# A change to a kernel

A Trainium2 kernel in raw Bass. Each change is traced through the code before it is run; then its result is given, and at the end why.

## The inputs

From the reference program:

~~~python
D_MODEL = 1024
BATCH = 1
SEQ = 512
DEPTH = 2
N_MIXERS = 2
N_POOL_LAYERS = (DEPTH + 1) // 2
N_ATTN_LAYERS = DEPTH // 2
POOL_WINDOWS = (2, 4, 8, 16)
N_POOL_GROUPS = len(POOL_WINDOWS)
POOL_GC = D_MODEL // N_POOL_GROUPS
HEAD_DIM = 64
N_HEADS = D_MODEL // HEAD_DIM
N_KV_HEADS = 4
N_GROUPS = N_HEADS // N_KV_HEADS
WINDOW = 128
BLOCK = 128
QKV_DIM = (N_HEADS + 2 * N_KV_HEADS) * HEAD_DIM
D_FF = 2816
CONV_W = 3
RMS_EPS = 1e-6
DEPTH_2 = 1
N_MIXERS_2 = 4
D_FF_2 = 4 * D_MODEL
CONV_KERNEL = 31
SHORT_CONV = 3
FOX_HEADS = 16
FOX_HEAD_DIM = D_MODEL // FOX_HEADS
Q_BLOCK = 128
GLA_HEADS = 4
GLA_DK = D_MODEL // 2
GLA_DV = D_MODEL
GLA_DK_HEAD = GLA_DK // GLA_HEADS
GLA_DV_HEAD = GLA_DV // GLA_HEADS
GLA_GATE_RANK = 16
GLA_TAU = 16.0
GLA_CHUNK = 64
_drawn_inputs = setup_inputs
def setup_inputs(seed=0):
    out = dict(first_inputs(seed))
    for name, value in second_inputs(seed + 1).items():
        if name != "x":
            out[name + "_2"] = value
    return out
def setup_inputs(seed=0):
    import zlib
    import numpy as np
    out = dict(_drawn_inputs(seed))
    spreads = {}
    factors = {'attn_b_qkv': 3.691,
     'attn_sinks': 3.156,
     'ffn_conv_b': 3.04,
     'a_b_in_2': 4.511,
     'a_ln_b_2': 5.132,
     'a_b_out_2': 3.093}
    for name, (base, spread) in spreads.items():
        noise = np.random.default_rng([zlib.crc32(name.encode()), seed]).standard_normal(out[name].shape)
        drawn = base * np.exp(spread * noise) if base else spread * noise
        out[name] = jnp.asarray(drawn.astype(out[name].dtype))
    for name, factor in factors.items():
        out[name] = (out[name] * factor).astype(out[name].dtype)
    return out
~~~

## The kernel

This version passes the check below. Parts that the changes do not touch are left out, as marked.

~~~python
from contextlib import ExitStack
import numpy as np
import concourse.bass as bass
from concourse import mybir
F32 = mybir.dt.float32
F32R = mybir.dt.float32r
ALU = mybir.AluOpType
ACT = mybir.ActivationFunctionType
AX_X = mybir.AxisListType.X
P = 128
D = 1024
T = 512
C = D // P
NBLK = T // P
EPS = 1e-6
WINDOWS = (2, 4, 8, 16)
PAD = max(WINDOWS)
HEADS, KV, HD = 16, 4, 64
REP = HEADS // KV
FF_PAIRS = 2816 // P
# ... lines 21 to 37 stand in the diff
LN_FILL = (1, 6, 11)
LN_UNITS = 3
BAND_BANKS = (4, 5, 6, 7, 2, 3, 4, 5)
KT = 8
MASKED = -1.0e30
OVERLAY = 17584
MIX_STEPS = 16
VEC_PARTS = [("pool_b", C), ("pool_scale", C), ("g_mix0", C), ("g_mix1", C), ("g_ffn0", C), ("g_ffn1", C),
             ("g_final", C), ("g_mix2", C), ("g_mlp2", C), ("b_qkv", 12), ("b_in", 2 * C), ("conv_b", C),
             ("ln_g", C), ("ln_b", C), ("b_out", C), ("sinks", HEADS), ("glu", 2 * FF_PAIRS * 8),
             ("conv_w", C * TAPS)]
VEC = {}
_at = 0
for _name, _n in VEC_PARTS:
    VEC[_name] = _at
    _at += _n
VEC_COLS = _at
CST_DIST, CST_INV, CST_ID = 0, 2 * P, 2 * P + PAD
# ... lines 56 to 69 left out
class Phase:
    def __init__(self, name, weights, units, tiles, unit, chain):
        self.name, self.weights, self.units, self.tiles = name, weights, units, tiles
        self.unit, self.chain = unit, chain
        self.end_chain = chain + (2 * units if name == "pool" else units)
def plan(w):
    phases, unit, chain = {}, 0, 0
    def add(name, weights, units, tiles):
        nonlocal unit, chain
        phases[name] = ph = Phase(name, weights, units, tiles, unit, chain)
        unit, chain = unit + units, ph.end_chain
    def add_mlp(kind, parts, per_part):
# ... lines 82 to 85 left out
        for what, q in order:
            if what == "up":
                add(f"{kind}_up{q}", w[f"{kind}_up{q}"], per_part * parts[q], C)
            else:
                add(f"{kind}_down{q}", w[f"{kind}_down{q}"], C, parts[q])
    add("pool", w["pool"], 4, 4)
    add_mlp("ffn0", FF_PARTS, 2)
    add("qkv", w["qkv"], 12, C)
    add("wo", w["wo"], C, C)
    add_mlp("ffn1", FF_PARTS, 2)
    add("ain", w["ain"], 2 * C, C)
    add("aout", w["aout"], C, C)
    add_mlp("mlp", MLP_PARTS, 1)
    return phases, unit, chain
def row(t, c):
    if isinstance(c, int):
        return t[:, c, :]
    return t[:, bass.ds(c, 1), :].rearrange("p o n -> p (o n)")
def col(t, e):
    return t[:, e:e + 1] if isinstance(e, int) else t[:, bass.ds(e, 1)]
def run(eng, step, n, peel_first=False, peel_last=False):
# ... lines 107 to 111 left out
    elif hi > lo:
        with eng.Fori(lo, hi) as i:
# ... lines 114 to 116 left out
def build(nc, xT, vec_in, cst_in, w_in, out):
    ph, UNITS, CHAINS = plan(w_in)
    order = list(ph.values())
    with ExitStack() as ctx:
        def sb(name, shape, dt=F32, scope=ctx):
            return scope.enter_context(nc.sbuf_tensor(name, shape, dt))
        def sem(name):
            return ctx.enter_context(nc.semaphore(name))
        whi = sb("whi", [P, SLOTS, KT * P], F32R)
        wlo = sb("wlo", [P, SLOTS, KT * P], F32R)
# ... lines 127 to 155 left out
        with ExitStack() as own:
            hv = sb("hv", [P, C, T], F32, own)
            hc = sb("hc", [P, HC, TAPS - 1 + T], F32, own)
            dg = sb("dg", [P, DIAGS, max(PE_TAPS) // SHIFTS, SHIFTS, GROUP], F32, own)
            tapped = sb("tapped", [P, PARTS, T], F32, own)
            shifted = sb("shifted", [P, 2, SHIFTS, max(PE_TAPS) - SHIFTS + T], F32, own)
# ... lines 162 to 170 left out
        q_scale = sb("q_scale", [P, C])
        r1 = sb("r1", [P, T])
        rms = sb("rms", [P, T])
        rinv = sb("rinv", [P, T])
        ssum = sb("ssum", [P, 2, T])
        sq = sb("sq", [P, 2, T])
        u = sb("u", [P, 4, 2 + T])
        tmp = sb("tmp", [P, 4, T])
        gate = sb("gate", [P, 2, T])
        prod = sb("prod", [P, 2, T])
        bank = [ctx.enter_context(nc.psum_tensor(f"bank{b}", [P, T], F32)) for b in range(8)]
        acc = bank[0:4]
        norm = bank[4:6]
        taps = bank[5]
        x_in = [sem(f"x_in{q}") for q in range(4)]
        head_loaded = sem("head_loaded")
        vec_loaded = sem("vec_loaded")
        cst_loaded = sem("cst_loaded")
# ... lines 189 to 194 stand in the diff
        xh_ready = sem("xh_ready")
        xl_ready = sem("xl_ready")
        sq_ready = sem("sq_ready")
        squared = sem("squared")
        pair_summed = sem("pair_summed")
        early_summed = sem("early_summed")
        all_summed = sem("all_summed")
        x_half = sem("x_half")
        ssum_ready = sem("ssum_ready")
        norm_done = sem("norm_done")
        rms_ready = sem("rms_ready")
        rinv_ready = sem("rinv_ready")
        near_steps = sem("near_steps")
        mix_steps = sem("mix_steps")
        mixed_act = sem("mixed_act")
        mixed_dve = sem("mixed_dve")
        mean_ready = sem("mean_ready")
        res_biased = sem("res_biased")
# ... lines 213 to 273 left out
        def wo_ends(j):
            return sum(wo_unit_end(i) for i in range(j + 1))
        def wait_wo_evicted(eng, j):
            if wo_unit_end(j):
                eng.wait_ge(acc_free, ph["wo"].chain + wo_ends(j))
            else:
                eng.wait_ge(wo_free, j + 1 - wo_ends(j))
# ... lines 281 to 284 left out
            return sq[:, c] if c < 2 else tmp[:, c - 2] if c < 6 else gate[:, c - 6]
        on = slice(PAD, PAD + P + PAD)
        NORMS = ["pool", "ffn0", "qkv", "ffn1", "ain", "mlp"]
        GAIN = {"pool": "g_mix0", "ffn0": "g_ffn0", "qkv": "g_mix1", "ffn1": "g_ffn1", "mlp": "g_mlp2"}
        X = {"ffn0": 0, "qkv": C, "ffn1": 2 * C, "ain": 4 * C, "mlp": 5 * C}
        SS = {"ffn0": 1, "qkv": 10, "ffn1": 19, "ain": 36, "mlp": 36 + 17}
        SQ = {"ffn0": 0, "qkv": 8, "ffn1": 16, "ain": 32, "mlp": 48}
        ND = {"ffn0": 0, "qkv": 1, "ffn1": 2, "ain": 3, "mlp": 5}
        RR = {"pool": 0, "ffn0": 1, "qkv": 2, "ffn1": 3, "ain": 4, "mlp": 7}
        pair0, act0 = {}, {}
        pairs = acts = 0
        for name in ph:
            kind, _, part = name.rpartition("_up")
            if kind.startswith("ffn"):
                pair0[name], act0[name] = pairs, acts
                pairs, acts = pairs + FF_PARTS[int(part)], acts + FF_PARTS[int(part)]
            elif kind == "mlp":
                act0[name] = acts
# ... lines 303 to 308 stand in the diff
        @block.sync
        def _(sp):
            def load(p, i, k):
                unit = p.unit + SLOTS * i + k
# ... lines 313 to 326 stand in the diff
                sp.wait_ge(lo_done, p.unit + e - SLOTS + 1)
                sp.dma_start(raw[:, e % SLOTS, :], p.weights[QKV_ORDER[e]]).then_inc(w_loaded[e % SLOTS], 16)
            def load_wo(p, e):
                kh, c = e // SLOTS, 2 * (e % SLOTS)
                sp.wait_ge(lo_done, p.unit + e - SLOTS + 1)
                sp.dma_start(raw[:, e % SLOTS, :].rearrange("p (c n) -> p c n", c=2),
                             p.weights[c:c + 2, :, 4 * kh * P:4 * (kh + 1) * P].rearrange("c p n -> p c n"))\
                    .then_inc(w_loaded[e % SLOTS], 16)
            def load_pairs():
                w, i = VEC["conv_w"], CST_ID
                for s in range(SHIFTS):
                    rows = slice(s * GROUP, (s + 1) * GROUP)
                    sp.dma_start(pair_id[rows, :], cst_in[0:GROUP, i:i + GROUP]).then_inc(pairs_loaded, 16)
                    for g in range(SHIFTS):
                        n = C * TAPS - s
                        sp.dma_start(pair_w[rows, g, 0:n], vec_in[g * GROUP:(g + 1) * GROUP, w + s:w + s + n])\
                            .then_inc(pairs_loaded, 16)
            def shift_hc(c):
                n = PE_TAPS[c] - SHIFTS + T
                sp.wait_ge(hc_ready, c + 2)
                if c >= 2:
                    sp.wait_ge(conv_done, c - 1)
                for g in range(SHIFTS):
                    for s in range(SHIFTS):
                        sp.dma_start(shifted[s * GROUP:(s + 1) * GROUP, c % 2, g, 0:n],
                                     hc[g * GROUP:(g + 1) * GROUP, c % HC, s:s + n]).then_inc(hc_shifted[c % 2], 16)
            def load_conv_stage():
                ain, aout = ph["ain"], ph["aout"]
                shifts = {2 * c + KT - 2: c for c in range(C)}
                for n in range(ain.units + aout.units):
                    p, e = (ain, n) if n < ain.units else (aout, n - ain.units)
# ... lines 358 to 360 left out
            for p in order:
                if p.name == "ffn0_up0":
                    sp.wait_ge(x_in[3], 16)
                if p.name == "pool":
                    load(p, 0, 0)
                    sp.dma_start(res[:, 0:2, 2 * P:T], xT[:, 0:2, 2 * P:T]).then_inc(x_in[0], 16)
# ... lines 367 to 374 left out
                elif p.name == "ain":
                    load_conv_stage()
                elif p.name != "aout":
                    run(sp, lambda i: [load(p, i, k) for k in range(SLOTS)], p.units // SLOTS)
            last = ph["mlp_down3"]
            for c in range(C):
                sp.wait_ge(acc_free, last.chain + c + 1)
                sp.dma_start(out[:, c, :], res[:, c, :]).then_inc(stored, 16)
            sp.wait_ge(stored, 16 * C)
        @block.gpsimd
        def _(pool):
            pool.wait_ge(setup, 1)
            pool.wait_ge(cst_loaded, 16)
            for g in range(2):
                pool.wait_ge(squared, 2 * g + 2)
                nc.gpsimd.tensor_tensor(square_of(2 * g), square_of(2 * g), square_of(2 * g + 1), ALU.add)\
                    .then_inc(early_summed, 1)
            pool.wait_ge(early_summed, 2)
            nc.gpsimd.tensor_tensor(square_of(0), square_of(0), square_of(2), ALU.add).then_inc(early_summed, 1)
            nc.gpsimd.tensor_copy(near[:, 0, PAD:PAD + P], ident).then_inc(near_steps, 1)
            for g in range(4):
                pool.wait_ge(near_steps, g + 2)
                nc.gpsimd.tensor_tensor(near[:, g + 1, on], near[:, g, on],
                                        near[:, g, PAD - (1 << g):2 * PAD + P - (1 << g)], ALU.add)\
                    .then_inc(near_steps, 1)
            def add_squares(name):
                per = 2 if name == "ain" else 1
                for n in range(per * C):
                    which = n % 2 if name == "ain" else 0
                    x = (prod if name == "ain" and n // 2 % 2 else sq)[:, n % 2, :]
                    pool.wait_ge(sq_ready, SQ[name] + n + 1)
                    pool.wait_ge(ssum_ready, SS[name] + n + 1)
                    nc.gpsimd.tensor_tensor(ssum[:, which, :], ssum[:, which, :], x, ALU.add)\
                        .then_inc(ssum_ready, 1)
            add_squares("ffn0")
            add_squares("qkv")
            for s in range(len(STEPS)):
                k0 = P if STEPS[s][1] == 0 else 0
                pool.wait_ge(den_steps, 2 * s + 2)
                a = prob[:, s % 3, :, k0:2 * P]
                nc.gpsimd.tensor_tensor(a, a, stat[:, 5, s, :].rearrange("p (i o) -> p i o", o=1)
                                        .broadcast_to([P, REP, 2 * P - k0]), ALU.mult).then_inc(p_scaled, 1)
            for m in range(2 * C):
                at = slice(m // C * 2 * P, (m // C + 1) * 2 * P)
                pool.wait_ge(sq_ready, SQ["ffn1"] + m + 1)
                pool.wait_ge(ssum_ready, SS["ffn1"] + m + 1)
                nc.gpsimd.tensor_tensor(ssum[:, 0, at], ssum[:, 0, at], sq[:, m % 2, at], ALU.add)\
                    .then_inc(ssum_ready, 1)
# ... lines 423 to 428 stand in the diff
                    a = tapped[:, made % PARTS, :] if k == 1 else prod[:, c % 2, :]
                    pool.wait_ge(tapped_ready, made + k + 1)
                    if k > 1:
                        pool.wait_ge(tapped_steps, adds)
                    nc.gpsimd.tensor_tensor(prod[:, c % 2, :], a, tapped[:, (made + k) % PARTS, :], ALU.add)\
                        .then_inc(tapped_steps, 1)
                    adds += 1
                made += POOL_TAPS[c]
            add_squares("mlp")
        @block.tensor
        def _(pe):
            def three(out_, hi, lo, mh, ml, first, last):
                nc.tensor.matmul(out_, hi, mh, start=first, stop=False)
                nc.tensor.matmul(out_, hi, ml, start=False, stop=False)
# ... lines 443 to 449 stand in the diff
                    mm = three(acc[k][:], whi[:, k, w], wlo[:, k, w], hi[:, t, :], lo[:, t, :],
                               t == 0, t == p.tiles - 1)
# ... lines 452 to 458 stand in the diff
                        sum_features(norm_name)
                        if norm_name == "ain":
                            sum_features(norm_name, 1)
                    pe.wait_ge(xl_ready, X[norm_name] + t + 1 + (C if norm_name == "ffn1" else 0))
                    w = slice(t * P, (t + 1) * P)
                    for k in range(n):
                        mm = three(acc[k][:], whi[:, k, w], wlo[:, k, w], xh[:, t, :], xl[:, t, :],
                                   t == 0, t == C - 1)
                        if t == C - 1:
                            mm.then_inc(chain_done, 1)
                if norm_name == "ffn0":
                    sum_features(norm_name)
            def sum_features(name, which=0):
                adds = 17 if name in ("ain", "ffn1") else 9
                pe.wait_ge(ssum_ready, SS[name] + adds)
                if which == 0:
                    pe.wait_ge(rms_ready, RR[name])
                nc.tensor.matmul(norm[which][:], ones[:], ssum[:, which, :], start=True, stop=True)\
                    .then_inc(norm_done, 1)
            def project(name, first, peel_last=False):
                p = ph[name]
                def step(i):
                    peeled = first is not None and isinstance(i, int) and i == 0
# ... lines 482 to 486 left out
                run(pe, step, p.units // SLOTS - int(peel_last), peel_first=first is not None)
            def down(name, buf, acts_before):
                p = ph[name]
# ... lines 490 to 499 left out
            def project_pooled(g):
# ... lines 501 to 504 left out
                pe.wait_ge(lo_done, g + 1)
# ... lines 506 to 524 left out
            def window_mean(c):
# ... lines 526 to 530 left out
                elif c >= 6:
# ... lines 532 to 551 left out
            p = ph["qkv"]
            wo = ph["wo"]
# ... lines 554 to 602 left out
            def qkv_tile(x):
                u, t = FIRST_UNITS + x // C, x % C
                k, w = u % SLOTS, slice(t * P, (t + 1) * P)
                if t == 0:
                    pe.wait_ge(lo_done, p.unit + u + 1)
                    pe.wait_ge(acc_free, p.chain + u - 1)
                mm = three(acc[u % 2][:], whi[:, k, w], wlo[:, k, w], xh[:, t, :], xl[:, t, :], t == 0, t == C - 1)
                if t == C - 1:
                    mm.then_inc(chain_done, 1)
            def wo_tile(x):
# ... lines 613 to 618 left out
                at = acc[j % 2 + 2 * (last_pass and c % 4 >= 2)]
                if t == 0:
                    pe.wait_ge(lo_done, unit + 1)
# ... lines 622 to 624 left out
                    elif last_pass and c in (2, 3):
# ... lines 626 to 628 left out
                mm = three(at[:, 0:2 * P], whi[:, k, w], wlo[:, k, w], ohi[:, 4 * kh + t, tok_],
# ... lines 630 to 665 left out
            p = ph["ain"]
            def convolve(c):
# ... lines 668 to 672 left out
                pairs = PE_TAPS[c] // SHIFTS
# ... lines 674 to 679 left out
            def statistics(c):
                if c == 0:
                    pe.wait_ge(rms_ready, RR["ain"] + 2)
# ... lines 683 to 688 left out
            for c in range(C):
                if c == 0:
                    first_chains("ain", "ain")
# ... lines 692 to 699 left out
                statistics(c)
            def fill(n):
                for _ in range(n):
                    nc.tensor.matmul(acc[3][:, 0:P], ones[:], ones[:], start=True, stop=True)
            p = ph["aout"]
            pe.wait_ge(acc_free, p.chain)
            fill(LN_FILL[0])
            pe.wait_ge(sums_out, 1)
            for b in range(NBLK):
                mm = nc.tensor.matmul(norm[1][:, 2 * b:2 * b + 2], token_sums_of[:, b * P:(b + 1) * P],
                                      cst[:, CST_ID:CST_ID + P:GROUP], start=True, stop=True)
            mm.then_inc(sqsum_done, 1)
            fill(LN_FILL[1])
            for j, spread in enumerate((scales_on_diagonal, offsets_on_diagonal)):
                pe.wait_ge(spread_ready, j + 1)
                for b in range(NBLK):
                    mm = nc.tensor.matmul(bank[6 + j][:, b * P:(b + 1) * P], ones[:], spread[:, b * P:(b + 1) * P],
# ... lines 717 to 723 stand in the diff
                for k in range(LN_UNITS):
                    mm = three(acc[k][:], whi[:, k, w], wlo[:, k, w], yhi[:, t, :], ylo[:, t, :],
                               t == 0, t == C - 1)
                    if t == C - 1:
                        mm.then_inc(chain_done, 1)
            for k in range(LN_UNITS, p.units):
                chain(p, k // SLOTS, k % SLOTS, yhi, ylo)
            feed_forward("mlp", MLP_PARTS)
        @block.scalar
        def _(act):
            def split_hi(base, i, k, tiles=KT):
                if isinstance(i, int) and base + SLOTS * i + k >= UNITS:
                    return
                s, unit = k % SLOTS, base + SLOTS * i + k
                act.wait_ge(w_loaded[s], loads(base, i, k))
                if not (isinstance(unit, int) and unit < SLOTS):
                    act.wait_ge(chain_done, used(unit - SLOTS))
                nc.scalar.activation(whi[:, s, 0:tiles * P], raw[:, s, 0:tiles * P], ACT.Copy)\
                    .then_inc(hi_done, 1)
            def prepare(name, c, buf, reads_done):
                if name == "ain":
# ... lines 745 to 747 left out
                if name in SS:
                    act.wait_ge(ssum_ready, SS[name] + (2 * c - 1 if name == "ain" else c))
                if reads_done:
                    act.wait_ge(chain_done, reads_done)
                nc.scalar.activation(row(xh, c), row(res, c), ACT.Copy, scale=gain).then_inc(xh_ready, 1)
                if name == "ain":
                    x = prod if buf else sq
                    nc.scalar.activation(x[:, 0, :], row(res, c), ACT.Square).then_inc(sq_ready, 1)
                    nc.scalar.activation(x[:, 1, :], row(res, c), ACT.Square, scale=v("g_final", c))\
# ... lines 757 to 759 left out
            def root(name, which=0):
                act.wait_ge(norm_done, ND[name] + 1)
                nc.scalar.activation(rms[:], norm[which][:], ACT.Sqrt, scale=1.0 / D, bias=eps[:, 0:1])\
                    .then_inc(rms_ready, 1)
            def finish(name, norm_name, reads_done):
                p = ph[name]
                def step(i):
                    for k in range(SLOTS):
                        if not (name == "aout" and isinstance(i, int) and i == 0 and k == 0):
                            split_hi(p.unit, i, k + AHEAD)
                        act.wait_ge(acc_free, p.chain + SLOTS * i + k + 1)
                        prepare(norm_name, SLOTS * i + k, k % 2, reads_done)
                run(act, step, C // SLOTS, peel_first=(name == "aout"))
            def plain(name, peel_last=False):
                p = ph[name]
                run(act, lambda i: [split_hi(p.unit, i, k + AHEAD) for k in range(SLOTS)], p.units // SLOTS,
                    peel_last=peel_last)
            def ffn_up(name, layer, buf, first, buffer_free):
                p = ph[name]
                pair_base, act_base, q0 = pair0[name], act0[name], pair0[name] % FF_PAIRS
                def step(i):
                    for b in range(2):
                        pair = pair_base + 2 * i + b
                        for j in range(2):
                            k = 2 * b + j
                            split_hi(p.unit, i, k + AHEAD)
                            if first and isinstance(i, int) and i == 0 and k == 0:
# ... lines 787 to 790 left out
                            nc.scalar.activation(tmp[:, k, :], u[:, k, 2:2 + T], ACT.Identity,
                                                 scale=col(vec, par + 2), bias=col(vec, par + 3))\
# ... lines 793 to 798 left out
                        nc.scalar.activation(row(ahi[:, buf], 2 * i + b), prod[:, b, :], ACT.Copy)\
                            .then_inc(act_hi, 1)
                run(act, step, p.units // SLOTS, peel_first=bool(first))
            def mlp_up(name, buf, first, buffer_free):
                p, act_base = ph[name], act0[name]
                def step(i):
                    for k in range(SLOTS):
                        split_hi(p.unit, i, k + AHEAD)
                        if first and isinstance(i, int) and i == 0 and k == 0:
# ... lines 808 to 810 left out
                        nc.scalar.activation(row(ahi[:, buf], SLOTS * i + k), tmp[:, k, :], ACT.Copy)\
                            .then_inc(act_hi, 1)
                run(act, step, p.units // SLOTS, peel_first=bool(first))
            def feed_forward(kind, parts, layer, next_norm):
                n = len(parts)
                for q in range(n):
                    up = f"{kind}_up{q}"
                    free = ph[f"{kind}_down{q - 2}"].end_chain if q >= 2 else ph[up].chain
                    if kind == "mlp":
                        mlp_up(up, q % 2, kind if q == 0 else None, free)
                    else:
                        ffn_up(up, layer, q % 2, kind if q == 0 else None, free)
                    if q:
                        plain(f"{kind}_down{q - 1}")
                if next_norm:
                    finish(f"{kind}_down{n - 1}", next_norm, ph[f"{kind}_up{n - 1}"].end_chain)
# ... lines 827 to 847 left out
            def weigh_pooled(g):
                act.wait_ge(w_loaded[g], 16)
                nc.scalar.activation(wg[:, g, 0, :].rearrange("p (o n) -> p o n", o=2),
                                     raw[:, g, 0:4 * P].rearrange("p (o t n) -> p o t n", o=2, t=2)[:, :, 0, :],
                                     ACT.Copy, scale=v("g_mix0", 2 * g)).then_inc(hi_done, 1)
# ... lines 853 to 856 left out
            def evict_pooled(n):
# ... lines 858 to 860 left out
                nc.scalar.activation(zT[:, g, 2 * h:2 * h + 2, :], acc[n % 4][:].rearrange("p (b d) -> p b d", b=2),
                                     ACT.Copy).then_inc(acc_free, 1)
            def weigh_mixed(b):
                nc.scalar.activation(mixed[:, b], mix[:, 1 if b == 0 else 0], ACT.Copy, scale=rinv4[:, b:b + 1])\
# ... lines 865 to 882 left out
            nc.scalar.activation(rms4[:], norm[0][:, 0:NBLK], ACT.Sqrt, scale=1.0 / D, bias=eps[:, 0:1])\
# ... lines 884 to 898 left out
            p = ph["qkv"]
            wo = ph["wo"]
            def qkv_out(u):
                m = QKV_ORDER[u]
                act.wait_ge(acc_free, p.chain + u + 1)
                if m < C:
                    act.wait_ge(q_scales, 2)
                    nc.scalar.activation(row(qkvT, m), tmp[:, u % SLOTS, :], ACT.Identity, bias=qb[:, m:m + 1],
                                         scale=qs[:, m:m + 1]).then_inc(qkv_ready, 1)
# ... lines 908 to 910 left out
            def copy_v(pr):
                act.wait_ge(vT_done, pr + 1)
                nc.scalar.activation(vt[:, :, pr, :], bank[7][:].rearrange("p (n d) -> p n d", n=NBLK),
                                     ACT.Copy).then_inc(v_ready, 1)
# ... lines 915 to 922 left out
            def copy_pT(s):
# ... lines 924 to 927 left out
                for b in range(b0, 2):
                    last = nc.scalar.activation(pT[:, s % 2, b, :], bank[4 + b][:], ACT.Copy)
                last.then_inc(pT_ready, 1)
            def out_hi(s):
                act.wait_ge(pv_done, s + 1)
                nc.scalar.activation(o_at(ohi, s), bank[6][:, 0:2 * P].rearrange("p (j q) -> p j q", j=2), ACT.Copy)\
                    .then_inc(o_hi, 1)
            def prepare_half(m):
                th, c = divmod(m, C)
                at = slice(th * 2 * P, (th + 1) * 2 * P)
                wait_wo_evicted(act, len(WO_HALVES) - 2 * C + m)
                act.wait_ge(ssum_ready, SS["ffn1"] + m)
                act.wait_ge(chain_done, ph["qkv"].end_chain)
                nc.scalar.activation(xh[:, c, at], res[:, c, at], ACT.Copy, scale=v("g_ffn1", c)).then_inc(xh_ready, 1)
                nc.scalar.activation(sq[:, m % 2, at], res[:, c, at], ACT.Square).then_inc(sq_ready, 1)
# ... lines 943 to 945 left out
            for m in range(FIRST_UNITS):
                split_hi(p.unit, 0, m + AHEAD)
# ... lines 948 to 972 left out
            feed_forward("ffn1", FF_PARTS, 1, "ain")
            p = ph["ain"]
            def diagonals(c, part=0, parts=1):
# ... lines 976 to 979 left out
                pairs = PE_TAPS[c] // SHIFTS
                for q in range(part * pairs // parts, (part + 1) * pairs // parts):
                    e = c * TAPS + SHIFTS * q
                    for g in range(SHIFTS):
                        last = nc.scalar.activation(dg[:, c % DIAGS, q, g, :], pair_id[:], ACT.Copy,
                                                    scale=pair_w[:, g, e:e + 1])
                if part == parts - 1:
                    last.then_inc(diag_ready, 1)
            def products(c, ks):
                for k in ks:
                    n = sum(POOL_TAPS[:c]) + k
                    if n >= PARTS:
                        m = n - PARTS
                        cm = next(j for j in range(C) if m < sum(POOL_TAPS[:j + 1]))
                        act.wait_ge(tapped_steps, sum(POOL_TAPS[:cm]) - cm + max(m - sum(POOL_TAPS[:cm]), 1))
                    tap = PE_TAPS[c] + k
                    nc.scalar.activation(tapped[:, n % PARTS, :], hc[:, c % HC, tap:tap + T], ACT.Identity,
# ... lines 997 to 1002 stand in the diff
                    act.wait_ge(stats_done, c - 1)
                nc.scalar.activation(sq[:, c % 2, :], hv[:, c, :], ACT.Square).then_inc(hv_squared, 1)
            def sigmoid(c):
                act.wait_ge(acc_free, p.chain + 2 * c + 1)
                nc.scalar.activation(gate[:, c % 2, :], tmp[:, 2 * (c % 2), :], ACT.Sigmoid,
                                     bias=v("b_in", C + c)).then_inc(sig_ready, 1)
            split_hi(p.unit, 0, AHEAD)
            act.wait_ge(rinv_ready, 6)
            nc.scalar.activation(rms[:], rinv[:], ACT.Sqrt, scale=1.0 / D, bias=eps[:, 1:2])\
                .then_inc(rms_ready, 1)
            nc.scalar.activation(r1[:], norm[0][:], ACT.Sqrt, scale=1.0 / D, bias=eps[:, 0:1])\
                .then_inc(rms_ready, 1)
            diagonals(0)
            sigmoid(0)
            split_hi(p.unit, 0, AHEAD + 1)
            for c in range(C):
                act.wait_ge(hc_ready, c + 2)
                products(c, range(2))
                if c >= 2:
                    square(c - 2)
                products(c, range(2, LAST_DIAGS))
                if c + 1 == C - 1:
                    diagonals(c + 1, 0, 2)
                    products(c, range(LAST_DIAGS, LAST_DIAGS + 1))
                    sigmoid(c + 1)
                    products(c, range(LAST_DIAGS + 1, POOL_TAPS[c]))
                else:
                    products(c, range(LAST_DIAGS, POOL_TAPS[c]))
                if c < C - 1:
# ... lines 1032 to 1043 stand in the diff
                    split_hi(p.unit, 0, 2 * c + 2 + AHEAD)
            nc.scalar.activation(eps[:, 4:5], eps[:, 0:1], ACT.Sqrt)
            square(C - 2)
            square(C - 1)
            act.wait_ge(stats_done, C)
            nc.scalar.activation(token_sums_of, norm[0][:], ACT.Copy).then_inc(sums_out, 1)
            act.wait_ge(moments, 4)
            nc.scalar.activation(rms[:, 4 * NBLK:5 * NBLK], rms[:, 3 * NBLK:4 * NBLK], ACT.Sqrt).then_inc(rms_ready, 1)
            nc.scalar.activation(eps[:, 4:5], eps[:, 0:1], ACT.Silu)
            for c in range(C):
                act.wait_ge(ln_scaled, c + 1)
                nc.scalar.activation(hv[:, c, :], hv[:, c, :], ACT.Silu, scale=v("ln_g", c), bias=v("ln_b", c))\
                    .then_inc(ln_silu, 1)
                act.wait_ge(ln_silu, c + 1)
                nc.scalar.activation(yhi[:, c, :], hv[:, c, :], ACT.Copy).then_inc(ln_hi, 1)
            finish("aout", "mlp", ph["ain"].end_chain)
            feed_forward("mlp", MLP_PARTS, None, None)
        @block.vector
        def _(dve):
            V = nc.vector
            def split_lo(base, i, k, tiles=KT):
                if isinstance(i, int) and base + SLOTS * i + k >= UNITS:
                    return
                s = k % SLOTS
                dve.wait_ge(hi_done, base + SLOTS * i + k + 1)
                V.tensor_tensor(wlo[:, s, 0:tiles * P], raw[:, s, 0:tiles * P],
                                whi[:, s, 0:tiles * P].bitcast(F32), ALU.subtract).then_inc(lo_done, 1)
            def prepare(name, c):
                gain = col(gfm, c) if name == "ain" else v(GAIN[name], c)
# ... lines 1073 to 1081 left out
            def add_residual(p, i, k):
                c = SLOTS * i + k
                dve.wait_ge(chain_done, p.chain + c + 1)
                V.tensor_tensor(row(res, c), acc[k][:], row(res, c), ALU.add).then_inc(acc_free, 1)
            def finish(name, norm_name, out_bias=None):
                p = ph[name]
                def step(i):
                    for k in range(SLOTS):
                        c = SLOTS * i + k
                        if out_bias:
# ... lines 1092 to 1095 left out
                            V.scalar_tensor_tensor(row(res, c), acc[k][:], v(out_bias, c), row(res, c),
                                                   op0=ALU.add, op1=ALU.add).then_inc(acc_free, 1)
                        else:
                            add_residual(p, i, k)
                        if not (name == "aout" and isinstance(i, int) and i == 0 and k == 0):
                            split_lo(p.unit, i, k + AHEAD)
                        prepare(norm_name, c)
                run(dve, step, C // SLOTS, peel_first=(name == "aout"))
            def plain_down(name, peel_last=False):
                p = ph[name]
                def step(i):
                    for k in range(SLOTS):
                        split_lo(p.unit, i, k + AHEAD)
                        add_residual(p, i, k)
                run(dve, step, C // SLOTS, peel_last=peel_last)
            def ffn_up(name, layer, buf, first, rinv_count):
                p = ph[name]
                pair_base, act_base, q0 = pair0[name], act0[name], pair0[name] % FF_PAIRS
                def step(i):
                    for b in range(2):
                        pair = pair_base + 2 * i + b
                        par = VEC["glu"] + ((layer * FF_PAIRS + q0) * 2 + 2 * b) * 4 + 16 * i
                        split_lo(p.unit, i, 2 * b + AHEAD)
                        if first and isinstance(i, int) and i == 0 and b == 0:
# ... lines 1120 to 1124 left out
                        for shift, done, before in ((1, tap1_done, tap2_done), (0, tap0_done, tap1_done)):
                            for j in range(2):
                                k = 2 * b + j
                                dve.wait_ge(before, 2 * pair + j + 1)
                                V.scalar_tensor_tensor(tmp[:, k, :], u[:, k, shift:shift + T],
                                                       col(vec, par + 4 * j + shift), tmp[:, k, :],
                                                       op0=ALU.mult, op1=ALU.add).then_inc(done, 1)
                        split_lo(p.unit, i, 2 * b + 1 + AHEAD)
# ... lines 1133 to 1140 left out
            def mlp_up(name, buf, first, rinv_count):
                p, act_base = ph[name], act0[name]
                def step(i):
                    for k in range(SLOTS):
                        split_lo(p.unit, i, k + AHEAD)
                        if first and isinstance(i, int) and i == 0 and k == 0:
# ... lines 1147 to 1194 left out
            def weigh_pooled(g):
                dve.wait_ge(hi_done, g + 1)
                V.tensor_scalar(wg[:, g, 1, :].rearrange("p (o n) -> p o n", o=2),
                                raw[:, g, 0:4 * P].rearrange("p (o t n) -> p o t n", o=2, t=2)[:, :, 1, :],
                                v("g_mix0", 2 * g + 1), None, ALU.mult).then_inc(lo_done, 1)
            def pair_squares(g):
                dve.wait_ge(squared, 2 * g + 2)
                V.tensor_tensor(square_of(2 * g), square_of(2 * g), square_of(2 * g + 1), ALU.add)\
# ... lines 1203 to 1225 left out
            def add_pooled(c):
                dve.wait_ge(mean_ready, c + 1)
                dve.wait_ge(res_biased, c + 1)
                V.scalar_tensor_tensor(res[:, c, :], bank[BAND_BANKS[c]][:], v("pool_scale", c), res[:, c, :],
                                       op0=ALU.mult, op1=ALU.add).then_inc(pooled, 1)
# ... lines 1231 to 1237 left out
            V.tensor_tensor(square_of(4), square_of(4), square_of(6), ALU.add).then_inc(pair_summed, 1)
            dve.wait_ge(pair_summed, 3)
            dve.wait_ge(early_summed, 3)
            V.tensor_tensor(square_of(4), square_of(4), square_of(0), ALU.add).then_inc(all_summed, 1)
# ... lines 1242 to 1261 left out
            p = ph["qkv"]
            wo = ph["wo"]
# ... lines 1264 to 1269 left out
            def front(s):
# ... lines 1271 to 1275 left out
                for half in range(2):
                    for i in range(2):
                        j, h = 2 * half + i, 8 * pr + REP * half + 2 * ih + i
                        V.tensor_tensor_reduce(out=prob[:, s % 3, j, k0:2 * P],
                                               in0=acc[2 + half][:, i * 2 * P + k0:(i + 1) * 2 * P],
                                               in1=dist[:, k0:2 * P], scale=SLOPE[h], scalar=v("sinks", h),
                                               op0=ALU.add, op1=ALU.max, accum_out=stat[:, 0, s, j:j + 1])\
                            .then_inc(biased, 1)
                dve.wait_ge(biased, REP * (s + 1))
                at = VEC["sinks"] + 8 * pr
                sinks = vec[:, at:at + 8].rearrange("p (h i) -> p h i", h=2)[:, :, 2 * ih:2 * ih + 2]
# ... lines 1287 to 1289 left out
            def denominators(s):
                dve.wait_ge(exp_done, s + 1)
                V.tensor_tensor(stat[:, 4, s, :], stat[:, 3, s, :], stat[:, 4, s, :], ALU.add).then_inc(den_steps, 1)
# ... lines 1293 to 1298 left out
            def prepare_half(m):
                th, c = divmod(m, C)
                at = slice(th * 2 * P, (th + 1) * 2 * P)
                dve.wait_ge(xh_ready, X["ffn1"] + m + 1)
                V.scalar_tensor_tensor(xl[:, c, at], res[:, c, at], v("g_ffn1", c), xh[:, c, at].bitcast(F32),
                                       op0=ALU.mult, op1=ALU.subtract).then_inc(xl_ready, 1)
            def wo_add(j):
# ... lines 1306 to 1310 left out
                at = acc[j % 2 + 2 * (kh == 1 and th == 1 and c % 4 >= 2)]
                half = res[:, c, th * 2 * P:(th + 1) * 2 * P]
                V.tensor_tensor(half, at[:, 0:2 * P], half, ALU.add)\
# ... lines 1314 to 1320 left out
            for m in range(FIRST_UNITS):
                split_lo(p.unit, 0, m + AHEAD)
# ... lines 1323 to 1352 left out
            feed_forward("ffn1", FF_PARTS, 1, "ain", 4)
            p = ph["ain"]
            V.memset(hc[:, :, 0:TAPS - 1], 0.0).then_inc(hc_ready, 1)
            def own_taps(c):
                return range(PE_TAPS[c] + POOL_TAPS[c], TAPS - LATE_TAPS[c])
            def late_taps(c):
                return range(TAPS - LATE_TAPS[c], TAPS)
            def own_tap(c, n, k):
# ... lines 1361 to 1364 left out
                dve.wait_ge(tap_steps, sum(len(own_taps(j)) for j in range(c)) + n)
                V.scalar_tensor_tensor(hv[:, c, :] if n == len(own_taps(c)) - 1 else taps[:], x, w, taps[:],
                                       op0=ALU.mult, op1=ALU.add).then_inc(tap_steps, 1)
            def late_tap(c, n, k):
                x, w, at = hc[:, c % HC, k:k + T], v("conv_w", c * TAPS + k), bank[6 + c % 2][:]
                if n == 0:
                    dve.wait_ge(conv_done, c + 1)
                else:
                    dve.wait_ge(late_steps, sum(LATE_TAPS[:c]) + n)
                V.scalar_tensor_tensor(at, x, w, at, op0=ALU.mult, op1=ALU.add).then_inc(late_steps, 1)
            def collect(c):
                part = prod[:, c % 2, :]
                dve.wait_ge(tapped_steps, sum(POOL_TAPS[:c + 1]) - c - 1)
                if own_taps(c):
                    dve.wait_ge(tap_steps, sum(len(own_taps(j)) for j in range(c + 1)))
                    V.tensor_tensor(hv[:, c, :], part, hv[:, c, :], ALU.add).then_inc(own_added, 1)
                    part = hv[:, c, :]
                    dve.wait_ge(own_added, sum(1 for j in range(c + 1) if own_taps(j)))
                dve.wait_ge(late_steps, sum(LATE_TAPS[:c + 1]))
                dve.wait_ge(conv_done, c + 1)
                V.tensor_tensor(hv[:, c, :], bank[6 + c % 2][:], part, ALU.add).then_inc(hv_ready, 1)
            def evict(c, j):
                k = 2 * (c % 2) + j
                dve.wait_ge(chain_done, p.chain + 2 * c + j + 1)
                if j and c:
                    dve.wait_ge(tap_steps, sum(len(own_taps(e)) for e in range(c)))
                V.tensor_tensor(taps[:] if j else tmp[:, k, :], acc[k][:], rinv[:], ALU.mult).then_inc(acc_free, 1)
            def gated(c):
# ... lines 1393 to 1395 left out
                if c >= HC:
                    dve.wait_ge(tapped_ready, sum(POOL_TAPS[:c - HC + 1]))
                    dve.wait_ge(conv_done, c - HC + 1)
                V.scalar_tensor_tensor(hc[:, c % HC, TAPS - 1:TAPS - 1 + T], taps[:], v("b_in", c),
                                       gate[:, c % 2, :], op0=ALU.add, op1=ALU.mult).then_inc(hc_ready, 1)
                dve.wait_ge(hc_ready, c + 2)
            for c in range(C):
                if c == 0:
                    split_lo(p.unit, 0, AHEAD)
                    dve.wait_ge(norm_done, ND["ain"] + 2)
                    V.tensor_scalar(rinv[:], norm[0][:], EPS, None, ALU.mult).then_inc(rinv_ready, 1)
                    dve.wait_ge(rinv_ready, 5)
                    V.tensor_tensor(rinv[:], norm[1][:], rinv[:], ALU.add).then_inc(rinv_ready, 1)
                    V.memset(ssum[:], 0.0).then_inc(ssum_ready, 1)
                    dve.wait_ge(rms_ready, RR["ain"] + 1)
                    V.reciprocal(rinv[:], rms[:]).then_inc(rinv_ready, 1)
                    dve.wait_ge(rinv_ready, 7)
                    evict(0, 0)
                if c < C - 1:
                    gated(c)
                own, late = own_taps(c), late_taps(c - 1) if c else []
                rounds = max(len(own), LATE_START[c] + len(late))
                issued = [min(n, len(own)) + min(max(n - LATE_START[c], 0), len(late)) for n in range(rounds)]
                split_at = [next(n for n in range(rounds) if issued[n] >= m) for m in (1, 5)]
# ... lines 1420 to 1426 stand in the diff
                        if c == C - 2:
                            gated(C - 1)
                    if n < len(own):
                        own_tap(c, n, own[n])
                    if 0 <= n - LATE_START[c] < len(late):
                        late_tap(c - 1, n - LATE_START[c], late[n - LATE_START[c]])
                if c:
                    collect(c - 1)
            collect(C - 1)
            split_lo(p.unit, 0, 2 * C - 2 + AHEAD)
            split_lo(p.unit, 0, 2 * C - 1 + AHEAD)
            split_lo(p.unit, 0, 2 * C + AHEAD)
            def low(c):
                dve.wait_ge(ln_hi, c + 1)
                V.tensor_tensor(ylo[:, c, :], hv[:, c, :], yhi[:, c, :].bitcast(F32), ALU.subtract)\
                    .then_inc(ln_lo, 1)
            def spread_out(at, e):
                V.tensor_tensor(at.rearrange("p (b q) -> p b q", b=NBLK),
# ... lines 1445 to 1457 left out
            V.tensor_scalar(safe, var, 0.0, EPS, op0=ALU.max, op1=ALU.add).then_inc(moments, 1)
# ... lines 1459 to 1466 left out
            for c in range(C):
# ... lines 1468 to 1471 left out
                V.tensor_tensor(hv[:, c, :], bank[7][:], hv[:, c, :], ALU.add).then_inc(ln_scaled, 1)
# ... lines 1473 to 1477 left out
            finish("aout", "mlp", out_bias="b_out")
# ... lines 1479 to 1484 left out
def kernel(**inputs):
# ... lines 1486 to 1491 left out
    for layer in range(2):
        wi = a["ffn_w_in"][layer].reshape(D, 2, FF_PAIRS, P).transpose(0, 2, 1, 3).reshape(D, -1)
        at = 0
        for q, n in enumerate(FF_PARTS):
            w[f"ffn{layer}_up{q}"] = _units(wi[:, 2 * at * P:2 * (at + n) * P])
            w[f"ffn{layer}_down{q}"] = _units(a["ffn_w_out"][layer][at * P:(at + n) * P])
            at += n
# ... lines 1499 to 1506 left out
    w["ain"] = _units(a["a_w_in_2"][0].reshape(D, 2, C, P).transpose(0, 2, 1, 3).reshape(D, -1))
    w["aout"] = _units(a["a_w_out_2"][0])
    at = 0
    for q, n in enumerate(MLP_PARTS):
        w[f"mlp_up{q}"] = _units(a["mlp_w1_2"][0][:, at * P:(at + n) * P])
        w[f"mlp_down{q}"] = _units(a["mlp_w2_2"][0][at * P:(at + n) * P])
        at += n
# ... lines 1514 to 1539 left out
~~~

## The check

Each version is built for the chip and then run in the instruction-level simulator with its race detector on. The run must end, and the outputs must be finite and agree with the reference within bounds. A version can fail by a data race, a semaphore race, a deadlock, NaN or inf, wrong values, a read of memory that it has not written, or a refusal by the build. The simulator fills memory that was never written with NaN and refuses most reads of bytes that still belong to an earlier tile.

## Change 1, to the kernel above

~~~diff
--- before.py
+++ after.py
@@ -21,17 +21,18 @@
 FF_PARTS = (8, 8, 6)
 MLP_PARTS = (8, 8, 8, 8)
 TAPS = 31
-PE_TAPS = (8, 6, 6, 8, 8, 8, 14, 22)
+PE_TAPS = (8, 6, 6, 6, 6, 8, 12, 22)
 SHIFTS = 2
 GROUP = P // SHIFTS
 GATE_AT = 8
 DIAGS = 3
-POOL_TAPS = (11, 11, 11, 11, 11, 10, 9, 5)
-LATE_TAPS = (0, 6, 10, 12, 12, 13, 8, 0)
+POOL_TAPS = (11, 10, 9, 9, 9, 9, 8, 5)
+LATE_TAPS = (0, 7, 12, 16, 16, 14, 11, 0)
 LATE_START = (2, 2, 2, 0, 0, 0, 0, 4)
 PARTS = 9
 LAST_DIAGS = 5
 HC = 3
+ADDED = tuple(range(5, 17))
 SLOTS = 4
 AHEAD = 3
 WARM = 10
@@ -189,6 +190,8 @@
         w_loaded = [sem(f"w_loaded{s}") for s in range(SLOTS)]
         hi_done = sem("hi_done")
         lo_done = sem("lo_done")
+        low_negated = sem("low_negated")
+        low_added = [sem(f"low_added{s}") for s in range(SLOTS)]
         chain_done = sem("chain_done")
         acc_free = sem("acc_free")
         setup = sem("setup")
@@ -303,6 +306,21 @@
                 acts += MLP_PARTS[int(part)]
         def used(unit):
             return 2 * unit + 2 if isinstance(unit, int) and unit < 4 else unit + 5
+        def is_added(unit):
+            return isinstance(unit, int) and unit - ph["ain"].unit in ADDED
+        def low_parts(unit):
+            if isinstance(unit, int):
+                return unit + 1 - sum(ph["ain"].unit + e <= unit for e in ADDED)
+            return unit + 1
+        def added_in_slot(unit):
+            return sum(is_added(e) for e in range(unit % SLOTS, unit + 1, SLOTS))
+        def wait_low(eng, unit, passed=0):
+            if is_added(unit):
+                eng.wait_ge(low_added[unit % SLOTS], 16 * added_in_slot(unit))
+            else:
+                eng.wait_ge(lo_done, low_parts(unit) - passed)
+        def passed(p):
+            return len(ADDED) if p.unit > ph["aout"].unit else 0
         def loads(base, i, k):
             return 16 * (i + (base + k) // SLOTS + 1)
         block = ctx.enter_context(nc.Block())
@@ -313,14 +331,16 @@
                 if isinstance(unit, int) and unit < SLOTS:
                     free, at = None, unit - p.unit
                 elif isinstance(i, int):
-                    free, at = unit - SLOTS + 1, SLOTS * i + k
+                    free, at = low_parts(unit - SLOTS), SLOTS * i + k
                 else:
-                    free, at = sp.snap(unit - SLOTS + 1), sp.snap(SLOTS * i + k)
+                    free, at = sp.snap(unit - SLOTS + 1 - passed(p)), sp.snap(SLOTS * i + k)
                 if p.name == "ain":
                     at = at ^ 1
                 src = p.weights[at] if isinstance(at, int) else \
                     p.weights[bass.ds(at, 1)].rearrange("o p n -> p (o n)")
-                if free is not None:
+                if is_added(unit - SLOTS):
+                    sp.wait_ge(hi_done, unit - SLOTS + 1)
+                elif free is not None:
                     sp.wait_ge(lo_done, free)
                 sp.dma_start(raw[:, k, 0:p.tiles * P], src).then_inc(w_loaded[k], 16)
             def load_qkv(p, e):
@@ -423,6 +443,12 @@
             add_squares("ain")
             made = adds = 0
             for c in range(C):
+                for e in (2 * c + AHEAD, 2 * c + AHEAD + 1):
+                    if e in ADDED:
+                        pool.wait_ge(low_negated, ADDED.index(e) + 1)
+                        weights = ph["ain"].weights[e ^ 1] if e < 2 * C else ph["aout"].weights[e - 2 * C]
+                        nc.gpsimd.dma_start(wlo[:, e % SLOTS, :], weights, accum_op=ALU.add)\
+                            .then_inc(low_added[e % SLOTS], 16)
                 if c >= 2:
                     pool.wait_ge(hv_ready, c - 1)
                 for k in range(1, POOL_TAPS[c]):
@@ -443,7 +469,7 @@
                 return nc.tensor.matmul(out_, lo, mh, start=False, stop=last)
             def chain(p, i, k, hi, lo):
                 chain_no = p.chain + SLOTS * i + k
-                pe.wait_ge(lo_done, p.unit + SLOTS * i + k + 1)
+                wait_low(pe, p.unit + SLOTS * i + k, passed(p))
                 pe.wait_ge(acc_free, chain_no - 3)
                 for t in range(p.tiles):
                     w = slice(t * P, (t + 1) * P)
@@ -452,7 +478,7 @@
                 mm.then_inc(chain_done, 1)
             def first_chains(name, norm_name, n=2):
                 p = ph[name]
-                pe.wait_ge(lo_done, p.unit + n)
+                wait_low(pe, p.unit + n - 1)
                 pe.wait_ge(acc_free, p.chain + n - 4)
                 for t in range(C):
                     if t == C - 2 and norm_name != "ffn0":
@@ -717,7 +743,8 @@
                                           start=True, stop=True)
                 mm.then_inc(spread_done, 1)
             fill(LN_FILL[2])
-            pe.wait_ge(lo_done, p.unit + LN_UNITS)
+            wait_low(pe, p.unit)
+            wait_low(pe, p.unit + LN_UNITS - 1)
             for t in range(C):
                 pe.wait_ge(ln_lo, t + 1)
                 w = slice(t * P, (t + 1) * P)
@@ -997,6 +1024,10 @@
                                          scale=v("conv_w", c * TAPS + tap),
                                          bias=v("conv_b", c) if k == 0 else 0.0).then_inc(tapped_ready, 1)
             nc.scalar.activation(eps[:, 3:4], eps[:, 0:1], ACT.Sqrt)
+            def negate_high(e):
+                act.wait_ge(hi_done, p.unit + e + 1)
+                nc.scalar.activation(wlo[:, e % SLOTS, :], whi[:, e % SLOTS, :].bitcast(F32), ACT.Copy, scale=-1.0)\
+                    .then_inc(low_negated, 1)
             def square(c):
                 act.wait_ge(hv_ready, c + 1)
                 if c >= 2:
@@ -1032,12 +1063,14 @@
                     if c < C - 2:
                         split_hi(p.unit, 0, 2 * c + 2 + AHEAD)
                         sigmoid(c + 1)
+                        negate_high(2 * c + 2 + AHEAD)
                     if c + 1 == C - 1:
                         diagonals(c + 1, 1, 2)
                     else:
                         diagonals(c + 1)
                     if c < C - 2:
                         split_hi(p.unit, 0, 2 * c + 3 + AHEAD)
+                        negate_high(2 * c + 3 + AHEAD)
                 else:
                     split_hi(p.unit, 0, 2 * c + AHEAD)
                     split_hi(p.unit, 0, 2 * c + 1 + AHEAD)
@@ -1420,7 +1453,7 @@
                 gate_at = next((n for n in range(rounds) if issued[n] >= GATE_AT), rounds - 1)
                 for n in range(rounds):
                     for j in range(2):
-                        if n == split_at[j] and c < C - 1 and (c or j):
+                        if n == split_at[j] and c == 0 and j:
                             split_lo(p.unit, 0, 2 * c + j + AHEAD)
                     if n == gate_at and c < C - 1:
                         evict(c + 1, 0)
~~~

### Trace

1. The diff, hunk by hunk:
 - Constants: `PE_TAPS`, `POOL_TAPS` and `LATE_TAPS` change, and `ADDED` = 5..16 is new.
 - Semaphores: `low_negated` and four `low_added`.
 - Helpers: `is_added`, `low_parts`, `added_in_slot`, `wait_low`, `passed`.
 - SP `load`: the wait that frees a `raw` slot.
 - Pool: accumulating DMAs from DRAM into `wlo[:, e % SLOTS]`.
 - PE: `chain`, `first_chains` and the `aout` opening use `wait_low`.
 - ACT: `negate_high(e)` writes `wlo` from `whi`, called after `split_hi` of units 5..16.
 - DVE: `split_lo` inside the ain loop stays only for `c == 0 and j`.

2. Do the tap counts still close?
 - PE+POOL+LATE per c: 19, 23, 27, 31, 31, 31, 31, 27. Own taps: 12, 8, 4, 0, 0, 0, 0, 4, the same as before the change.
 - `PE_TAPS` are all even, so `PE_TAPS[c] // SHIFTS` is whole. The maximum stays 22, so `dg` and `shifted` keep their shapes.
 - `split_at` needs `issued >= 5` in every c. For c=0, rounds is 12 and `issued[5]` = 5. For c=1, rounds is 8. For c=2, late is 7 with start 2, so rounds is 9 and `issued[8]` = 4+6. For c=3, late is 12. For c=7, late is 11 with start 4. Each `next` finds a value, so this closes.

3. Is each unit's low part produced exactly once?
 - The old DVE loop made 2c+j+3 except c=0, j=0: units 4..16. The new one makes unit 4 only, then 17, 18 and 19 after the loop.
 - ACT negates 2c+5 and 2c+6 for c=0..5: units 5..16.
 - Pool at c issues 2c+3 and 2c+4 if in `ADDED`: c=1 gives 5 and 6, c=6 gives 15 and 16. The order equals `ADDED.index(e)+1`.
 - Count and order agree.

4. Does the DMA compute the same value?
 - `wlo` = -whi, then + weight. Source `weights[e ^ 1]` for e<16 matches `at ^ 1`. e=16 takes `aout` unit 0.
 - The Trainium skill's DMA page allows accumulate and cast only on the GpSimd path, which is the one used. The destination is SBUF and each element is named once.
 - That page also warns that an accumulate beside another access of the same bytes loses data. The writer before it is ordered by `low_negated`. The readers wait for the full 16 per DMA.
 - Slot 1 has e = 5, 9, 13. The negate of 9 follows `split_hi` of 9, which waits for the chain of 5, so two DMAs on one `low_added` are never in flight together.

5. Is `wlo` free when ACT negates? `split_hi` waits `chain_done, used(unit - SLOTS)` on the same queue. The negate then waits `hi_done, p.unit + e + 1`. The matmuls of the older unit have finished, so this closes. The `raw` slot of an added unit is read only by `split_hi`, and SP waits `hi_done, unit - SLOTS + 1`, which covers it.

6. Can Pool and ACT block each other? At c=1 Pool waits `low_negated` 1 and 2, issued by ACT at the end of its c=0. ACT's c=0 products need only Pool's c=0 additions, which come earlier on Pool. Later trips have the same distance. No cycle shows in the printed lines.

7. Does slot counting agree? Unit sums: pool 4, each ffn 44+24=68, qkv 12, wo 8, so `ain.unit` = 4+68+12+8+68 = 160, divisible by 4. `unit % SLOTS` equals `e % SLOTS`. `aout.unit` = 176 and `mlp_up0` starts at 184.

8. `lo_done` values in aout: for unit 178 (e=18), `low_parts` = 179-12 = 167. The true count after `split_lo` of 178 is 167. `wait_low(pe, p.unit)` waits for e=16 by `low_added[0]`. `passed(aout)` is 0, as `p.unit > ph["aout"].unit` is false. Correct.

9. `lo_done` values in mlp.
 - With a register i: `low_parts` returns `unit + 1`, and `lo_done, low_parts(unit) - passed` subtracts 12. Correct.
 - With an integer i: `return unit + 1 - sum(...)` already subtracts 12, and `chain` passes `passed(p)` = 12, which subtracts 12 again.
 - For unit 187 (`mlp_up0`, k=3) the needed count is 188-12 = 176, but PE waits only for 164. That was reached in the ain stage, when unit 4 was split: 165.
 - `load` avoids this: its integer branch uses `low_parts` alone.

10. Does an integer i reach `chain` in mlp? `project` calls `run(..., peel_first=first is not None)`, and its step tests `isinstance(i, int) and i == 0`. ACT and DVE peel `mlp_up0` the same way. `first_chains` covers n units, by default 2, with a correct wait for unit n-1. The remaining units of the peeled step would go through `chain(p, 0, k, ...)`. The exact call is in the omitted lines 482 to 486. The default n=2 and four units per step make k=2 and k=3 the natural remainder.

11. Does another wait hide the shortfall?
 - DVE's `finish("aout", ...)` splits up to k=3, i=1: 176+4+3+3 = 186, before its last `prepare`. PE waits for every `xl_ready` in `first_chains`, so 184..186 are ordered.
 - Unit 187 is split by `split_lo(p.unit, i, k + AHEAD)` at k=0 of `mlp_up`, after that last `xl_ready`.
 - PE's chain 3 also waits `acc_free, chain_no - 3` = `p.chain`, met by the last aout eviction, again before the split. The squares and `norm_done` side give nothing after it either.
 - ACT's `whi` write for 187 likewise follows its last prepare, and PE knew of it only through `lo_done`.
 - So the matmuls on slot 3 read `whi` and `wlo` with nothing ordering them after ACT's and DVE's writes.

12. If the second trip of `mlp_up0` is also an integer (omitted lines of `run`), chain 4+k waits for eviction k. DVE issues `split_lo(k+4)` after that eviction, so it is unordered too. This adds places but is not needed for step 11.

13. Weighing. The ain and aout accounting closes. The double subtraction in `wait_low` for integer units of the mlp phases leaves slot 3 unprotected at the first mlp group, so a data race between PE reads and ACT/DVE writes is expected. The remaining doubt lies in how the omitted lines call `chain`, and in whether the build accepts an accumulating float32r DMA.

Verdict before the run: it fails with a data race (chance of passing: 20 in 100).

### Result

The version failed with a data race.

~~~text
RaceCondition: Single-core race (core 0)
READ(whi) without proper synchronization with prior op WRITE(whi) which is Activation instruction #835, but this READ is only synchronized with Activation instructions through #834.
Prior Instruction I-8730 : ACT Activation wait:S[chain_done]>=188 out=[dt.float32r@whi_set+3072:[[4096, 128], [1, 1024]]] in=[dt.float32@raw_set+3072:[[4096, 128], [1, 1024]], 0, 1, 0] func=ActivationFunctionType.Copy  update:S[hi_done]++1
Current Instruction I-5427 :  PE Matmult wait:S[acc_free]>=188 out=[dt.float32@bank3_set:[[512, 128], [1, 512]]] in=[dt.float32r@xh_set:[[4096, 128], [1, 512]], dt.float32r@whi_set+3072:[[4096, 128], [1, 128]]] start_tensor_calc=True stop_tensor_calc=False tile_size=(128, 128) tile_position=(0, 0) 
~~~

## Trying a fix

Step 9 found it. PE's `acc_free` >= 188 marks chain 191, unit 187 in slot 3 (`whi` offset 3072); ACT's `chain_done` >= 188 is `used(183)`, its #835 write. A repair must subtract the twelve once; `wait_low` covers every integer trip.

~~~diff
--- before.py
+++ after.py
@@ -319,5 +319,5 @@
                 eng.wait_ge(low_added[unit % SLOTS], 16 * added_in_slot(unit))
             else:
-                eng.wait_ge(lo_done, low_parts(unit) - passed)
+                eng.wait_ge(lo_done, low_parts(unit) - (0 if isinstance(unit, int) else passed))
         def passed(p):
             return len(ADDED) if p.unit > ph["aout"].unit else 0
~~~

For unit 187 PE now waits for `lo_done` 176, which DVE's split of that unit supplies, and that split follows ACT's write through `hi_done`. Register trips still wait for unit + 1 - 12, and `load` already subtracts once. The higher count is reachable, because the split needs only older chains. What remains is a left-out wait on `lo_done` that still counts the twelve, or wrong values from the accumulating DMA. Chance of passing: 82 in 100.

The patched version passed the check.

The pass confirms that the single subtraction in `wait_low` closes the reported race and leaves no other failure that the check finds; the patched version was not run on a chip. It cures the fault and gives up nothing of the change. The forecast's "the split needs only older chains" is too narrow: `split_hi` also waits for `w_loaded`, the weight DMA. "Register trips still wait for unit + 1 - 12" holds after `aout`; in earlier phases `passed(p)` is 0.

## Why change 1 failed

A count wait orders a reader after a write only if its count cannot be reached without an increment that is ordered after that write. The message shows the PE read synchronized with Activation only through #834, one instruction short of the write. Before the change PE waited for `lo_done` >= 188 for this unit, which covered DVE's write of `wlo` and, through `hi_done`, ACT's write of `whi`. The Trainium skill's architecture page calls unsynchronized concurrent access a real hazard, so a chip could multiply with old or half-written weights (not run).

The trace in hindsight. The forecast was right. Step 9 decided it by finding 12 subtracted twice, and step 11 named slot 3, unit 187 and the ACT `whi` write. Step 9 has one false detail: "That was reached in the ain stage, when unit 4 was split: 165". The value 164 is reached one split earlier, at ain unit 3 (unit 163); splitting unit 4 gives 165. Step 10 rested on left-out lines for the call into `chain`; the PE instruction in the message settles it for k=3. Step 12 stays conditional on the omitted lines of `run`, and the patched version covers that trip as well. The build accepted the accumulating DMA, since the run reached the race check, and the patched version passed with it, which closes the doubt in step 13.

To carry over. When a change makes a semaphore count skip some units, evaluate the corrected wait once with an integer index and once with a loop register, in a phase after the skipped units, and check that the skip is subtracted exactly once on each path.
